# A change to a kernel

A Trainium2 kernel in raw Bass for eight cores. Each change is traced through the code before it is run; then its result is given, and at the end why.

## The inputs

From the reference program:

~~~python
D_MODEL = 1024
BATCH = 1
SEQ = 1024
DEPTH = 1
D_MIX = D_MODEL
ATTN_HEADS = 8
HEAD_DIM = 64
D_ATTN = ATTN_HEADS * HEAD_DIM
D_CONV = D_MIX - D_ATTN
CONV_GROUPS = 8
CONV_K = 31
DILATED_PATTERNS = ((128, 1), (512, 4), (2048, 16))
BLK = 128
D_FF = 2816
D_IN = 3 * D_ATTN + 2 * D_CONV
EPS = 1e-6
kernel_name = "hybrid_dilated_attn_conformer_conv_macaron"
_drawn_inputs = setup_inputs
def setup_inputs(seed: int = 0) -> dict:
    key = jax.random.key(seed)
    ks = jax.random.split(key, 20)
    L = DEPTH
    def nrm(k, shape, scale):
        return jax.random.normal(k, shape, jnp.float32) * scale
    def gain(k, shape):
        return 1.0 + 0.02 * jax.random.normal(k, shape, jnp.float32)
    return {
        "x": jax.random.normal(ks[0], (BATCH, SEQ, D_MODEL), jnp.float32),
        "ffn1_norm": gain(ks[1], (L, D_MODEL)),
        "ffn1_w_gate": nrm(ks[2], (L, D_MODEL, D_FF), D_MODEL ** -0.5),
        "ffn1_w_up": nrm(ks[3], (L, D_MODEL, D_FF), D_MODEL ** -0.5),
        "ffn1_w_down": nrm(ks[4], (L, D_FF, D_MODEL), D_FF ** -0.5),
        "mix_norm": gain(ks[5], (L, D_MODEL)),
        "w_in": nrm(ks[6], (L, D_MODEL, D_IN), D_MODEL ** -0.5),
        "q_norm": gain(ks[7], (L, HEAD_DIM)),
        "k_norm": gain(ks[8], (L, HEAD_DIM)),
        "conv_w": nrm(ks[9], (L, CONV_K, D_CONV), CONV_K ** -0.5),
        "conv_b": nrm(ks[10], (L, D_CONV), 0.02),
        "conv_ln_g": gain(ks[11], (L, D_CONV)),
        "conv_ln_b": nrm(ks[12], (L, D_CONV), 0.02),
        "w_out": nrm(ks[13], (L, D_MIX, D_MODEL), D_MIX ** -0.5),
        "ffn2_norm": gain(ks[14], (L, D_MODEL)),
        "ffn2_w_gate": nrm(ks[15], (L, D_MODEL, D_FF), D_MODEL ** -0.5),
        "ffn2_w_up": nrm(ks[16], (L, D_MODEL, D_FF), D_MODEL ** -0.5),
        "ffn2_w_down": nrm(ks[17], (L, D_FF, D_MODEL), D_FF ** -0.5),
    }
def setup_inputs(seed=0):
    import zlib
    import numpy as np
    out = dict(_drawn_inputs(seed))
    spreads = {}
    factors = {'ffn1_norm': 6.081,
     'mix_norm': 5.854,
     'q_norm': 8.0,
     'k_norm': 8.0,
     'conv_b': 29.312,
     'conv_ln_g': 47.432,
     'conv_ln_b': 56.912,
     'ffn2_norm': 7.826}
    for name, (base, spread) in spreads.items():
        noise = np.random.default_rng([zlib.crc32(name.encode()), seed]).standard_normal(out[name].shape)
        drawn = base * np.exp(spread * noise) if base else spread * noise
        out[name] = __import__('jax').numpy.asarray(drawn.astype(out[name].dtype))
    for name, factor in factors.items():
        out[name] = (out[name] * factor).astype(out[name].dtype)
    return out
~~~

## The kernel

This version passes the check below. Parts that the changes do not touch are left out, as marked.

~~~python
import concourse.bass as bass
from concourse import mybir
from contextlib import ExitStack
F32 = mybir.dt.float32
F32R = mybir.dt.float32r
ALU = mybir.AluOpType
ACT = mybir.ActivationFunctionType
AX = mybir.AxisListType
SBUF = 16512
P = 128
CORES = 8
D = 1024
SEQ = 1024
DT = D // P
FF = 2816
FT = FF // P
CHUNKS = FT // 2
HEADS, DH = 8, 64
PAIRS = HEADS // 2
# ... lines 20 to 23 left out
NQ = P
# ... lines 25 to 39 left out
UNIT = 1024
# ... lines 41 to 46 left out
U_WO = U_V + 4
U_FFN2 = U_WO + DT
UNITS = U_FFN2 + 6 * CHUNKS
WO_ORDER = [4, 5, 6, 0, 1, 7, 2, 3]
def gate_up_unit(c, j):
    return U_FFN2 + (j if c == 0 else 6 * c - 2 + j)
# ... lines 53 to 93 left out
def block_hi_order():
    order = [("front", 0), ("front", 1), ("back", 0), ("back", 1), ("unit", 2), ("unit", 3), ("unit", 4), ("unit", 5), ("key", X_T2),
             ("half", 0), ("key", X_T1), ("half", 1), ("pair", PLAIN), ("s12", PLAIN), ("s34", PLAIN), ("key", X_T3), ("key", X_T4),
             ("a22", PLAIN)]
    for k in range(PLAIN, FT):
        new = k + 1 < FT
        order += [("pair", k + 1), ("a22", k + 1)] if new else []
        order += [("half", k - 1)]
        order += [("s12", k + 1), ("s34", k + 1)] if new else [("half", k)]
    return {block: n + 1 for n, block in enumerate(order)}
def block_lo_order():
    order = [("front", 0), ("front", 1), ("back", 0), ("back", 1), ("unit", 2), ("unit", 3), ("unit", 4), ("unit", 5), ("half", 0),
             ("half", 1), ("key", X_T2), ("pair", PLAIN), ("s12", PLAIN), ("key", X_T1), ("s34", PLAIN), ("key", X_T3), ("key", X_T4),
             ("a22", PLAIN)]
    for k in range(PLAIN, FT):
        if k + 1 < FT:
            order += [("pair", k + 1), ("s12", k + 1), ("s34", k + 1), ("a22", k + 1), ("half", k - 1)]
        else:
            order += [("half", k - 1), ("half", k)]
# ... lines 113 to 115 left out
RAW_BASE = [16 * CHUNKS] * 2 + [16 + 32 * (CHUNKS - 1)] * 2 + [32 * len(range(i, FT, 3)) for i in range(3)] + [0] * 7
def half_done(j):
    c, h = divmod(j, 2)
    return 16 * (c + 1) if c in (0, CHUNKS - 1) else 16 * c + 8 * h + 8
# ... lines 120 to 136 left out
RING = [(U_FFN2 - U_CONV - IN_PLACE + i) % RAW for i in range(RAW)]
RAW_FIRST = [R_TMP, R_AHEAD, R_AHEAD + 1, R_H, RING[0], RING[1], R_H + 1, RING[2], RING[3]]
RAW_CYCLE = [R_TMP, R_H + 2, R_H + 3, R_AHEAD, R_H + 4, R_AHEAD + 1, R_H, RING[0], RING[1], R_H + 1, RING[2], RING[3]]
def slot_tables():
    raw, split = [], []
    for n in range(UNITS):
        m = n - U_FFN2
# ... lines 144 to 147 left out
            raw.append(R_PLACE + n - U_CONV if n < U_CONV + IN_PLACE else (n - U_CONV - IN_PLACE) % RAW)
            split.append((SPLIT_ORDER if n < U_Q else LATER_ORDER)[(n - U_CONV) % SPLIT])
        else:
            first = len(RAW_FIRST)
            raw.append(RAW_FIRST[m] if m < first else RAW_CYCLE[(m - first) % len(RAW_CYCLE)])
            split.append(FREED_ORDER[m % SPLIT_SLOTS])
    return raw, split
RAW_OF, SPLIT_OF = slot_tables()
HEAD_STEPS = [("probs", 0), ("probs", 1), ("weights", U_WO + 4), ("probs", 2), ("weights", U_WO + 5), ("probs", 3),
              ("weights", U_WO + 6), ("weights", U_WO + 7), ("head", 0), ("head", 1), ("weights", U_FFN2), ("head", 2), ("head", 3),
# ... lines 158 to 165 stand in the diff
    return U_Q <= n < U_WO + 4
C_G = {"ffn1": 0, "proj": 8, "ffn2": 16}
C_CW = 24
C_CB = C_CW + 4 * TAPS
C_LG = C_CB + 4
C_LB = C_LG + 4
C_QG = C_LB + 4
C_KG = C_QG + 1
C_N = C_KG + 1
S_NORM, S_ROWS, S_Q, S_K, S_N3, S_MAX, S_SUM, S_INV = 0, 6, 16, 24, 72, 80, 88, 96
S_N = 104
def build(nc, xT, stream, smalls, cols_in, ident_in, table_in, out):
    ctx = ExitStack()
    with ctx:
# ... lines 180 to 200 left out
        sm = at(210848, "sm", [P, S_N])
# ... lines 202 to 204 left out
        ident = at(211360, "ident", [P, P])
# ... lines 206 to 215 left out
        qh = at(98560, "qh", [P, PAIRS, NQ], F32R)
        wh = at(101376, "wh", [P, SPLIT, UNIT], F32R)
        mh = at(134144, "mh", [P, DT, NQ], F32R)
        wl = at(138240, "wl", [P, SPLIT, UNIT], F32R)
        ml = at(171008, "ml", [P, DT, NQ], F32R)
        ql = at(175104, "ql", [P, PAIRS, NQ], F32R)
        y = at(177152, "y", [P, 4, NQ])
        ahead = at(88576, "ahead", [P, AHEAD, UNIT])
        silu_out = at(201728, "silu_out", [P, 4, NQ])
        ps = ctx.enter_context(nc.psum_tensor("ps", [P, 8, 512], F32))
# ... lines 226 to 253 left out
        def split_buf(n, hi):
            s = SPLIT_OF[n]
            if s < SPLIT:
                return (wh if hi else wl)[:, s, :]
            s -= SPLIT
            if s < KH_FREED:
                return flat(kh if hi else kl, 0, UNIT, s * UNIT)
            return flat(xh if hi else xl, 0, UNIT, (s - KH_FREED) * UNIT)
# ... lines 262 to 265 left out
        def key_out(b, hi):
            skip = KT * P - KEYS if b == KT - 1 else 0
            return (kh if hi else kl)[:, :, KOFF[b] + skip:KOFF[b] + P]
# ... lines 269 to 273 left out
        def value_out(i, hi):
            buf = xh if hi else xl
# ... lines 276 to 278 left out
        def value(p, i, hi):
            buf = xh if hi else xl
            return buf[:, 4, p * P:(p + 1) * P] if i == KT - 1 else buf[:, p, i * P:(i + 1) * P]
        def pair_probs(p, hi):
            if p % 2 == 0:
                return flat(xh if hi else xl, 4, 2 * KW, ATT)
            return flat(kh if hi else kl, 0, 2 * KW, PAIRS * KEYS - 2 * KW)
        def turned_probs(n, hi):
            return pair_probs(n // 2, hi).rearrange("p (b e k) -> p b e k", e=2, k=P)[:, :, n % 2, :]
# ... lines 288 to 291 left out
        def score_bank(n):
            return 2 if n % 2 == 0 else 0
        def gated_hi(k, t):
            return kh[:, k % 4, th(t)]
        def gated_lo(k, t):
            return kl[:, k % 4, th(t)]
        STAT_BANK = {"ffn1": 4, "proj": 6}
        SCALE_BANK = {"ffn1": (5, 6), "proj": (7, 6)}
        TAP_BANK = 7
        def gain_in(d):
# ... lines 302 to 307 stand in the diff
        x_in = [[sem(f"x_in{t}_{d}") for d in range(4)] for t in range(2)]
        g_in = sem("g_in")
        c_in = sem("c_in")
        table_there = sem("table_there")
        front_in = [sem(f"front_in{n}") for n in range(2)]
        block_hi = sem("block_hi")
        block_lo = sem("block_lo")
        sums = sem("sums")
        t_raw = sem("t_raw")
        t1_diff = sem("t1_diff")
# ... lines 318 to 327 left out
        norms = {ph: {k: sem(f"{ph}_{k}") for k in
                      ("sq", "acc", "stat", "root", "inv", "kept", "spread", "scale", "along", "hi", "lo0", "lo1")}
# ... lines 330 to 347 left out
        qs = {k: sem(f"q_{k}") for k in ("done", "sq", "sum", "root", "inv", "tok", "turn", "gain", "hi", "lo")}
        ks = {k: sem(f"k_{k}") for k in ("done", "sq", "sum", "root", "inv", "tok", "turn", "hi", "lo")}
        ln = {k: sem(f"ln_{k}") for k in ("mean", "cent", "sq", "var", "root", "inv", "scaled", "out", "hi", "lo")}
# ... lines 351 to 367 left out
        n3 = {k: sem(f"n3_{k}") for k in ("res", "sq", "sum", "root", "inv", "turn", "hi", "lo")}
        f2 = {k: sem(f"f2_{k}") for k in ("gu", "silu", "mul", "turn", "hi", "lo", "down")}
# ... lines 370 to 374 left out
        def wait_lo(eng, n):
            eng.wait_ge(w_lo[owner(n)], sum(owner(m) == owner(n) for m in range(U_CONV, n + 1)))
        def wait_raw(eng, n):
            eng.wait_ge(raw_in[RAW_OF[n]], RAW_BASE[RAW_OF[n]] + 16 * sum(RAW_OF[m] == RAW_OF[n] for m in range(U_CONV, n + 1)))
        def wait_used(eng, n):
# ... lines 380 to 392 left out
            else:
                for c in range(CHUNKS):
                    for j in range(4):
                        if gate_up_unit(c, j) == n:
                            eng.wait_ge(f2["gu"], 4 * c + j + 1)
                    for f in range(2):
                        if down_unit(c, f) == n:
                            eng.wait_ge(f2["down"], 2 * c + f + 1)
# ... lines 401 to 421 left out
        def _(sp):
            def load_unit(n):
# ... lines 424 to 426 left out
                elif RAW_OF[n] == R_TMP:
                    sp.wait_ge(ks["sum"], KT)
                    sp.wait_ge(qs["lo"], 1)
# ... lines 430 to 465 left out
            for t in range(2):
# ... lines 467 to 471 left out
                if t == 0:
                    sp.dma_start(cols[:, :], cols_in).then_inc(c_in, 16)
                    sp.dma_start(ident[:, :], ident_in).then_inc(c_in, 16)
# ... lines 475 to 503 left out
        def _(pool):
            def lo_part(n):
                pool.wait_ge(w_hi, n - U_CONV + 1)
                pool.tensor_tensor(split_buf(n, False), raw_buf(n), split_buf(n, True).bitcast(F32),
                                   ALU.subtract).then_inc(w_lo["pool"], 1)
            for k in range(PLAIN):
                for t in range(2):
                    pool.wait_ge(norms["ffn1"]["along"], t + 1)
                    pool.wait_ge(g_silu[t], k + 1)
                    pool.tensor_tensor(tmp[:, t, :], tmp[:, t, :], along[:, t, :], ALU.mult).then_inc(g_scaled[t], 1)
            def sigmoid_scaled(p):
                pool.wait_ge(norms["proj"]["along"], 1)
                pool.wait_ge(sig_done, p + 1)
                pool.tensor_tensor(tmp[:, p % 2, 0:CONV], tmp[:, p % 2, 0:CONV], along[:, 0, C0:HALF], ALU.mult).then_inc(sig_scaled, 1)
# ... lines 518 to 535 left out
        def _(act):
            def hi_part(n):
                wait_raw(act, n)
                before = last_before(SPLIT_OF, n)
                if before is not None:
                    wait_used(act, before)
                elif SPLIT_OF[n] > SPLIT:
                    act.wait_ge(o_done, PAIRS)
                elif n >= U_FFN2:
                    act.wait_ge(s_done, HEADS)
                elif n < U_CONV + IN_PLACE:
                    wait_product(act, FT - 2, ("P2", "P7")[n - U_CONV])
                elif n < U_CONV + 6:
                    wait_product(act, FT - 1, "P4")
                else:
                    act.wait_ge(down_done, half_done(FT - 3) if n == U_CONV + 6 else 16 * CHUNKS)
                nc.scalar.activation(split_buf(n, True), raw_buf(n), ACT.Copy).then_inc(w_hi, 1)
# ... lines 553 to 618 left out
            def half_hi(j):
                act.wait_ge(raw_in[LANE_HALF + j % 3], 32 * (j // 3 + 1))
                nc.scalar.activation(two(bh, half_slot(j)), two(br, half_slot(j)), ACT.Copy).then_inc(block_hi, 1)
            def turned_hi_x(i, done):
# ... lines 623 to 627 left out
                nc.scalar.activation(xoh[:, i, :, :].rearrange("p a n -> p (a n)"), xraw[:, i, :, :].rearrange("p a n -> p (a n)"),
                                     ACT.Copy).then_inc(block_hi, 1)
            def unit_hi(n):
# ... lines 631 to 633 left out
                else:
                    act.wait_ge(norms["ffn1"]["scale"], 2)
                    wait_up_in(act, 2)
                nc.scalar.activation(two(bh, UNIT_SLOT[n]), two(br, UNIT_SLOT[n]), ACT.Copy).then_inc(block_hi, 1)
# ... lines 638 to 674 left out
            for k in range(PLAIN, FT):
# ... lines 676 to 681 left out
                nc.scalar.activation(tmp[:, 0, :], ps[:, product_bank(k, "P1"), 0:HALF], ACT.Copy).then_inc(p1_read, 1)
# ... lines 683 to 693 left out
                for t in (1, 0):
                    act.wait_ge(g_scaled[t], 2 * k - PLAIN + 1)
                    nc.scalar.activation(tmp[:, t, :], tmp[:, t, :], ACT.Silu).then_inc(g_silu[t], 1)
# ... lines 697 to 699 left out
                nc.scalar.activation(kh[:, k % 4, :], kraw[:, k % 4, :], ACT.Copy).then_inc(act_hi, 1)
# ... lines 701 to 731 left out
            nc.scalar.activation(hq[:, :], flat(ps, 4, D), ACT.Copy).then_inc(hq_ready, 1)
# ... lines 733 to 739 left out
            def k_square(b):
# ... lines 741 to 745 left out
                nc.scalar.activation(flat(tmp, 0, ATT), ps[:, K_BANKS[b], :], ACT.Square,
                                     scale=sm[:, row_column(b):row_column(b) + 1]).then_inc(ks["sq"], 1)
            def k_root(b):
                act.wait_ge(ks["sum"], b + 1)
                nc.scalar.activation(sm[:, k_columns(b)], sm[:, k_columns(b)], ACT.Sqrt, bias=eps_col[:, 0:1],
                                     scale=1.0 / DH).then_inc(ks["root"], 1)
            def k_hi(b):
                act.wait_ge(ks["turn"], b + 1)
                nc.scalar.activation(key_out(b, True), key_turned(b), ACT.Copy, scale=consts[:, C_KG:C_KG + 1]).then_inc(ks["hi"], 1)
            def v_out(n):
# ... lines 756 to 758 left out
                nc.scalar.activation(value_out(i, True), ps[rows, V_BANKS[n], :].rearrange("p (a n) -> p a n", n=P),
                                     ACT.Copy, scale=sm[rows, row_column(i):row_column(i) + 1]).then_inc(v_hi, 1)
            def exponent(n):
                act.wait_ge(s_masked, n + 1)
                nc.scalar.activation(probs(n), probs(n), ACT.Exp, bias=sm[:, S_MAX + n:S_MAX + n + 1], scale=-1.0,
                                     accum_out=sm[:, S_SUM + n:S_SUM + n + 1]).then_inc(s_exp, 1)
# ... lines 765 to 768 left out
            nc.scalar.activation(flat(tmp, 2, ATT), ps[:, 4, :], ACT.Square, scale=sm[:, S_ROWS + KT:S_ROWS + KT + 1]).then_inc(qs["sq"], 1)
# ... lines 770 to 774 left out
            nc.scalar.activation(sm[:, S_Q:S_Q + HEADS], sm[:, S_Q:S_Q + HEADS], ACT.Sqrt, bias=eps_col[:, 0:1],
                                 scale=1.0 / DH).then_inc(qs["root"], 1)
# ... lines 777 to 779 left out
            nc.scalar.activation(qh[:, :, :].rearrange("p a n -> p (a n)"), flat(tmp, 2, ATT), ACT.Copy).then_inc(qs["hi"], 1)
# ... lines 781 to 794 left out
            hi_part(U_WO)
# ... lines 796 to 798 left out
            hi_part(U_WO + 1)
# ... lines 800 to 802 left out
            hi_part(U_WO + 2)
            hi_part(U_WO + 3)
            v_out(1)
            act.wait_ge(ln["scaled"], 4)
            for k in range(4):
                nc.scalar.activation(y[:, k, :], y[:, k, :], ACT.Silu, bias=consts[:, C_LB + k:C_LB + k + 1]).then_inc(ln["out"], 1)
            act.wait_ge(ln["out"], 4)
            nc.scalar.activation(mh[:, 4:8, :], y[:, :, :], ACT.Copy).then_inc(ln["hi"], 1)
# ... lines 811 to 817 left out
            def probs_hi(n):
# ... lines 819 to 821 left out
                nc.scalar.activation(turned_probs(n, True), turned_out(n), ACT.Copy).then_inc(pt_hi, 1)
            def head_hi(n):
# ... lines 824 to 826 left out
                nc.scalar.activation(mh[rows, p, :], ps[rows, 6 + p % 2, e * P:(e + 1) * P], ACT.Copy).then_inc(o_hi, 1)
            for step, n in HEAD_STEPS:
                {"probs": probs_hi, "head": head_hi, "weights": hi_part}[step](n)
            def gain_hi(d):
                act.wait_ge(n3["turn"], d // 4 + 1)
                if d % 4 >= 2:
                    act.wait_ge(n3["lo"], d - 1)
                g = C_G["ffn2"] + d
                nc.scalar.activation(mh[:, gain_place(d), :], gain_in(d), ACT.Copy, scale=consts[:, g:g + 1]).then_inc(n3["hi"], 1)
            for n in range(AFTER_HEADS, AFTER_HEADS + 3):
                hi_part(n)
            for c in range(2):
                if c:
                    hi_part(AFTER_HEADS + 3)
# ... lines 841 to 843 left out
                if c:
                    act.wait_ge(n3["sq"], 1)
                nc.scalar.activation(silu_out[:, :, :].rearrange("p a n -> p (a n)"), hq[:, c * 512:(c + 1) * 512], ACT.Square,
                                     accum_out=sm[:, S_N3 + c:S_N3 + c + 1]).then_inc(n3["sq"], 1)
            act.wait_ge(n3["sum"], 1)
            nc.scalar.activation(sm[:, S_N3 + 3:S_N3 + 4], sm[:, S_N3 + 2:S_N3 + 3], ACT.Sqrt, bias=eps_col[:, 0:1],
                                 scale=1.0 / D).then_inc(n3["root"], 1)
            def turned_hi(c):
                act.wait_ge(f2["turn"], c + 1)
                if c >= 2:
# ... lines 854 to 860 stand in the diff
                act.wait_ge(n3["inv"], 1)
                if c >= 2:
                    act.wait_ge(f2["mul"], c - 1)
                nc.scalar.activation(silu_out[:, 2 * (c % 2):2 * (c % 2) + 2, :].rearrange("p a n -> p (a n)"),
                                     ps[:, c % 2, 0:256], ACT.Silu, scale=sm[:, S_N3 + 4:S_N3 + 5]).then_inc(f2["silu"], 1)
# ... lines 866 to 871 stand in the diff
                if lo_by_pool(n):
                    return
                dve.wait_ge(w_hi, n - U_CONV + 1)
                nc.vector.tensor_tensor(split_buf(n, False), raw_buf(n), split_buf(n, True).bitcast(F32),
                                        ALU.subtract).then_inc(w_lo["dve"], 1)
            def inverse(ph, t):
                m = norms[ph]
                c = slice(3 * t, 3 * t + 3) if ph == "ffn1" or t == 0 else slice(S_ROWS + 2, S_ROWS + KT + 1)
                dve.wait_ge(m["root"], t + 1)
                nc.vector.reciprocal(sm[:, c], sm[:, c]).then_inc(m["inv"], 1)
                if ph == "ffn1":
                    dve.wait_ge(m["inv"], t + 1)
                    nc.vector.scalar_tensor_tensor(out=sm[:, c], in0=ps[:, STAT_BANK[ph], c], scalar=0.0, in1=sm[:, c],
                                                   op0=ALU.is_gt, op1=ALU.mult).then_inc(m["kept"], 1)
            def norm_lo(ph, t, d):
                m, g = norms[ph], C_G[ph] + d
                dve.wait_ge(m["hi"], 8 * t + d + 1)
                out_hi = x_plain(d, t, True) if ph == "ffn1" else xh[:, d, th(t)]
                out_lo = x_plain(d, t, False) if ph == "ffn1" else xl[:, d, th(t)]
                nc.vector.scalar_tensor_tensor(out=out_lo, in0=h[:, d, th(t)], scalar=consts[:, g:g + 1],
                                               in1=out_hi.bitcast(F32), op0=ALU.mult, op1=ALU.subtract).then_inc(m[f"lo{t}"], 1)
            nc.vector.memset(eps_col[:, 0:1], EPS).then_inc(const_ready, 1)
            nc.vector.memset(ones[:, :], 1.0 / ATT).then_inc(const_ready, 1)
            for n in range(2):
                s = UNIT_SLOT[n]
                dve.wait_ge(block_hi, HI["front", n])
                nc.vector.tensor_tensor(bl[:, s, :], br[:, s, :], bh[:, s, :].bitcast(F32), ALU.subtract).then_inc(block_lo, 1)
            dve.wait_ge(g_in, 16)
            for d in range(DT):
                if d == 4:
                    for n in range(2):
                        s = UNIT_SLOT[n] + 1
                        dve.wait_ge(block_hi, HI["back", n])
                        nc.vector.tensor_tensor(bl[:, s, :], br[:, s, :], bh[:, s, :].bitcast(F32), ALU.subtract).then_inc(block_lo, 1)
# ... lines 906 to 910 left out
            for n in (2, 3):
                s = UNIT_SLOT[n]
                dve.wait_ge(block_hi, HI["unit", n])
                nc.vector.tensor_tensor(two(bl, s), two(br, s), two(bh, s).bitcast(F32), ALU.subtract).then_inc(block_lo, 1)
            inverse("ffn1", 0)
            nc.vector.tensor_scalar(negqg[:, :], consts[:, C_QG:C_QG + 1], -(DH ** -0.5), None, ALU.mult)
            def scaled_gate(k, t):
# ... lines 918 to 921 left out
                nc.vector.tensor_tensor(tmp[:, t, :], ps[:, 2 * t, 0:HALF], along[:, t, :], ALU.mult).then_inc(g_read[t], 1)
            def gate_product(k, t):
# ... lines 924 to 927 left out
                nc.vector.tensor_tensor(tmp[:, 2 + t, :], tmp[:, t, :], ps[:, 2 * t + 1, 0:HALF], ALU.mult).then_inc(u_read[t], 1)
            def gated_rest(k, t):
                dve.wait_ge(act_hi, 2 * k + t + 1)
                nc.vector.tensor_tensor(gated_lo(k, t), tmp[:, 2 + t, :], gated_hi(k, t).bitcast(F32), ALU.subtract).then_inc(act_lo, 1)
            def add_down(q):
                c, d, t = DOWN_ORDER[q]
                dve.wait_ge(down_done, q + 1)
                nc.vector.scalar_tensor_tensor(out=h[:, d, th(t)], in0=ps[:, 4 + q % 4, 0:HALF], scalar=0.5, in1=h[:, d, th(t)],
                                               op0=ALU.mult, op1=ALU.add).then_inc(down_added, 1)
            def key_difference():
                nc.vector.tensor_tensor(xraw[:, X_T1, :, :], h[:, 0:4, th(1)], h[:, 0:4, th(0)], ALU.subtract).then_inc(t1_diff, 1)
            def key_gain():
                dve.wait_ge(t1_diff, 1)
                for d in range(4):
                    g = C_G["ffn1"] + d
                    nc.vector.tensor_scalar(xraw[:, X_T1, d, :], xraw[:, X_T1, d, :], consts[:, g:g + 1], None, ALU.mult).then_inc(t_raw, 1)
            def key_sum(i, minus, first, t):
                for d in range(4):
                    g = C_G["ffn1"] + first + d
                    dve.wait_ge(t_raw, (0 if i == X_T2 else 4) + d + 1)
                    nc.vector.scalar_tensor_tensor(out=xraw[:, i, d, :], in0=h[:, first + d, th(t)], scalar=consts[:, g:g + 1],
                                                   in1=xraw[:, minus, d, :], op0=ALU.mult, op1=ALU.subtract).then_inc(t_raw, 1)
            def key_lo(i):
                dve.wait_ge(block_hi, HI["key", i])
                dve.wait_ge(t_raw, 16)
                nc.vector.tensor_tensor(xol[:, i, :, :].rearrange("p a n -> p (a n)"), xraw[:, i, :, :].rearrange("p a n -> p (a n)"),
                                        xoh[:, i, :, :].rearrange("p a n -> p (a n)").bitcast(F32), ALU.subtract).then_inc(block_lo, 1)
            def s1_s2(k):
# ... lines 956 to 964 left out
                nc.vector.tensor_tensor(s2, s1, a11, ALU.subtract).then_inc(sums, 1)
            def s3_s4(k):
# ... lines 967 to 970 left out
                nc.vector.tensor_tensor(s3, a21[:, k % 2, :], a11, ALU.subtract).then_inc(sums, 1)
                dve.wait_ge(sums, 4 * (k - PLAIN) + 2)
                nc.vector.tensor_tensor(s4, a12, s2, ALU.subtract).then_inc(sums, 1)
            def pair_lo(k):
# ... lines 975 to 977 left out
                nc.vector.tensor_tensor(two(bl, s), two(br, s), two(bh, s).bitcast(F32), ALU.subtract).then_inc(block_lo, 1)
            def a22_lo(k):
# ... lines 980 to 982 left out
                nc.vector.tensor_tensor(bl[:, s, :], br[:, s, :], bh[:, s, :].bitcast(F32), ALU.subtract).then_inc(block_lo, 1)
            def sums_lo(k, group):
# ... lines 985 to 987 left out
                nc.vector.tensor_tensor(two(bl, s), two(br, s), two(bh, s).bitcast(F32), ALU.subtract).then_inc(block_lo, 1)
            def half_lo(j):
                s = half_slot(j)
                dve.wait_ge(block_hi, HI["half", j])
                nc.vector.tensor_tensor(two(bl, s), two(br, s), two(bh, s).bitcast(F32), ALU.subtract).then_inc(block_lo, 1)
            def act_rest(k):
                dve.wait_ge(act_hi, PLAIN + k + 1)
                nc.vector.tensor_tensor(kl[:, k % 4, :], kraw[:, k % 4, :], kh[:, k % 4, :].bitcast(F32), ALU.subtract).then_inc(act_lo, 1)
            def unit_lo(n):
                slot = UNIT_SLOT[n]
                dve.wait_ge(block_hi, HI["unit", n])
                nc.vector.tensor_tensor(two(bl, slot), two(br, slot), two(bh, slot).bitcast(F32), ALU.subtract).then_inc(block_lo, 1)
# ... lines 1000 to 1045 left out
            for k in range(PLAIN, FT):
# ... lines 1047 to 1074 left out
                nc.vector.tensor_tensor(far_gate, far_gate, along[:, 1, :], ALU.mult).then_inc(g_scaled[1], 1)
# ... lines 1076 to 1082 left out
                nc.vector.tensor_tensor(near_gate, near_gate, along[:, 0, :], ALU.mult).then_inc(g_scaled[0], 1)
# ... lines 1084 to 1091 left out
                nc.vector.tensor_tensor(near_gate, near_gate, along[:, 0, :], ALU.mult).then_inc(g_scaled[0], 1)
                wait_read(dve, k, "U1")
                nc.vector.tensor_tensor(far_up, far_up, along[:, 1, :], ALU.mult).then_inc(g_scaled[1], 1)
# ... lines 1095 to 1110 left out
                nc.vector.tensor_tensor(kraw[:, k % 4, :], flat(tmp, 0, KEYS), flat(tmp, 2, KEYS), ALU.mult).then_inc(gate_done, 1)
# ... lines 1112 to 1132 left out
            def conv_gate(p):
# ... lines 1134 to 1137 left out
                nc.vector.tensor_tensor(tmp[:, p % 2, 0:CONV], ps[:, 2 * (p % 2), 0:CONV], along[:, 0, C0:HALF], ALU.mult).then_inc(cg_read, 1)
# ... lines 1139 to 1142 left out
            def query_norm():
                dve.wait_ge(qs["root"], 1)
                nc.vector.reciprocal(sm[:, S_Q:S_Q + HEADS], sm[:, S_Q:S_Q + HEADS]).then_inc(qs["inv"], 1)
                dve.wait_ge(qs["inv"], 1)
                nc.vector.tensor_scalar(sm[:, S_Q:S_Q + HEADS], sm[:, S_Q:S_Q + HEADS], sm[:, S_ROWS + KT:S_ROWS + KT + 1], None,
                                        ALU.mult).then_inc(qs["inv"], 1)
                dve.wait_ge(qs["inv"], 2)
                nc.vector.tensor_tensor(qtok[:, :].rearrange("p (a n) -> p a n", n=DH), ps[:, 4, :].rearrange("p (a n) -> p a n", n=DH),
                                        sm[:, S_Q:S_Q + HEADS].unsqueeze(2).to_broadcast([P, HEADS, DH]), ALU.mult).then_inc(qs["tok"], 1)
# ... lines 1152 to 1155 left out
            def key_norm(b):
                dve.wait_ge(ks["root"], b + 1)
                nc.vector.reciprocal(sm[:, k_columns(b)], sm[:, k_columns(b)]).then_inc(ks["inv"], 1)
                dve.wait_ge(ks["inv"], 2 * b + 1)
                nc.vector.tensor_scalar(sm[:, k_columns(b)], sm[:, k_columns(b)], sm[:, row_column(b):row_column(b) + 1], None,
                                        ALU.mult).then_inc(ks["inv"], 1)
# ... lines 1162 to 1164 left out
                if b == 5:
                    dve.wait_ge(ks["turn"], 1)
                nc.vector.tensor_tensor(key_tile(b).rearrange("p (a n) -> p a n", n=DH),
                                        ps[:, K_BANKS[b], :].rearrange("p (a n) -> p a n", n=DH),
                                        sm[:, k_columns(b)].unsqueeze(2).to_broadcast([P, HEADS, DH]), ALU.mult).then_inc(ks["tok"], 1)
            def key_rest(b):
                dve.wait_ge(ks["hi"], b + 1)
                nc.vector.scalar_tensor_tensor(out=key_out(b, False), in0=key_turned(b), scalar=consts[:, C_KG:C_KG + 1],
                                               in1=key_out(b, True).bitcast(F32), op0=ALU.mult, op1=ALU.subtract).then_inc(ks["lo"], 1)
            def linear_unit(p):
# ... lines 1175 to 1178 left out
                nc.vector.tensor_tensor(spread[:, (p % 2) * CONV:(p % 2 + 1) * CONV], tmp[:, p % 2, 0:CONV], ps[:, 2 * (p % 2) + 1, 0:CONV],
                                        ALU.mult).then_inc(glu_done, 1)
# ... lines 1181 to 1194 left out
            for p in range(PAIRS):
# ... lines 1196 to 1198 left out
                for k in range(TAPS):
# ... lines 1200 to 1204 left out
                    if k < 2:
                        if p:
                            dve.wait_ge(tap_done, base)
                        nc.vector.tensor_scalar(total, src, w, consts[:, C_CB + p:C_CB + p + 1] if k == 0 else None,
                                                ALU.mult, *((ALU.add,) if k == 0 else ())).then_inc(tap_done, 1)
                    else:
                        dve.wait_ge(tap_done, base + k - 1)
                        nc.vector.scalar_tensor_tensor(out=y[:, p, :] if k == TAPS - 1 else total, in0=src, scalar=w, in1=total,
                                                       op0=ALU.mult, op1=ALU.add).then_inc(tap_done, 1)
                dve.wait_ge(tap_done, base + TAPS)
                nc.vector.tensor_tensor(y[:, p, :], y[:, p, :], ps[:, TAP_BANK, NQ:2 * NQ], ALU.add).then_inc(tap_done, 1)
            def v_rest(n):
# ... lines 1217 to 1219 left out
                nc.vector.scalar_tensor_tensor(out=value_out(i, False), in0=ps[rows, V_BANKS[n], :].rearrange("p (a n) -> p a n", n=P),
                                               scalar=sm[rows, row_column(i):row_column(i) + 1], in1=value_out(i, True).bitcast(F32),
                                               op0=ALU.mult, op1=ALU.subtract).then_inc(v_lo, 1)
            def masked(n):
                dve.wait_ge(s_done, n + 1)
                if n >= 4:
                    dve.wait_ge(ks["turn"], KT)
                nc.vector.tensor_tensor_reduce(probs(n), flat(ps, score_bank(n), KEYS), table(), 1.0, 3e38, ALU.add, ALU.min,
                                               sm[:, S_MAX + n:S_MAX + n + 1]).then_inc(s_masked, 1)
            def normalised(n):
                dve.wait_ge(s_exp, n + 1)
                nc.vector.reciprocal(sm[:, S_INV + n:S_INV + n + 1], sm[:, S_SUM + n:S_SUM + n + 1]).then_inc(s_inv, 1)
                dve.wait_ge(s_inv, n + 1)
                nc.vector.tensor_scalar(probs(n), probs(n), sm[:, S_INV + n:S_INV + n + 1], None, ALU.mult).then_inc(s_normed, 1)
# ... lines 1234 to 1239 left out
            dve.wait_ge(qs["turn"], 1)
            nc.vector.tensor_scalar(flat(tmp, 2, ATT), ps[:, 5, :], negqg[:, 0:1], None, ALU.mult).then_inc(qs["gain"], 1)
            key_norm(1)
            dve.wait_ge(ln["mean"], 1)
            nc.vector.tensor_tensor(y[:, :, :], y[:, :, :], ps[:, 7, 0:P].unsqueeze(1).to_broadcast([P, 4, P]), ALU.subtract).then_inc(ln["cent"], 1)
            key_sums(2)
            dve.wait_ge(qs["hi"], 1)
            nc.vector.tensor_tensor(ql[:, :, :].rearrange("p a n -> p (a n)"), flat(tmp, 2, ATT),
                                    qh[:, :, :].rearrange("p a n -> p (a n)").bitcast(F32), ALU.subtract).then_inc(qs["lo"], 1)
# ... lines 1249 to 1257 left out
            for k in range(4):
                nc.vector.scalar_tensor_tensor(out=y[:, k, :], in0=y[:, k, :], scalar=consts[:, C_LG + k:C_LG + k + 1], in1=rstd[:, :],
                                               op0=ALU.mult, op1=ALU.mult).then_inc(ln["scaled"], 1)
# ... lines 1261 to 1271 left out
            for n in range(4):
                softmax(2 * n)
                softmax(2 * n + 1)
                if n == 0:
                    dve.wait_ge(ln["hi"], 1)
                    nc.vector.tensor_tensor(ml[:, 4:8, :], y[:, :, :], mh[:, 4:8, :].bitcast(F32), ALU.subtract).then_inc(ln["lo"], 1)
                if n < 2:
                    v_rest(n + 3)
            normalised(HEADS - 1)
            v_rest(5)
            def probs_lo(n):
                dve.wait_ge(pt_hi, n + 1)
                nc.vector.tensor_tensor(turned_probs(n, False), turned_out(n), turned_probs(n, True).bitcast(F32),
                                        ALU.subtract).then_inc(pt_lo, 1)
            def head_lo(n):
                p, e = n // 2, n % 2
                rows = slice(DH * e, DH * e + DH)
# ... lines 1289 to 1308 stand in the diff
                nc.vector.scalar_tensor_tensor(out=ml[:, gain_place(d), :], in0=gain_in(d), scalar=consts[:, g:g + 1],
                                               in1=mh[:, gain_place(d), :].bitcast(F32),
                                               op0=ALU.mult, op1=ALU.subtract).then_inc(n3["lo"], 1)
            dve.wait_ge(n3["sq"], 2)
            nc.vector.tensor_tensor(sm[:, S_N3 + 2:S_N3 + 3], sm[:, S_N3:S_N3 + 1], sm[:, S_N3 + 1:S_N3 + 2], ALU.add).then_inc(n3["sum"], 1)
            lo_part(AFTER_HEADS + 3)
            dve.wait_ge(n3["root"], 1)
            nc.vector.reciprocal(sm[:, S_N3 + 4:S_N3 + 5], sm[:, S_N3 + 3:S_N3 + 4]).then_inc(n3["inv"], 1)
            def turned_lo(c):
                s = slice(2 * (c % 2), 2 * (c % 2) + 2)
# ... lines 1319 to 1325 stand in the diff
                dve.wait_ge(f2["silu"], c + 1)
                if c >= 2:
                    dve.wait_ge(f2["turn"], c - 1)
                nc.vector.scalar_tensor_tensor(out=y[:, s, :].rearrange("p a n -> p (a n)"), in0=ps[:, c % 2, 256:512],
                                               scalar=sm[:, S_N3 + 4:S_N3 + 5], in1=silu_out[:, s, :].rearrange("p a n -> p (a n)"),
                                               op0=ALU.mult, op1=ALU.mult).then_inc(f2["mul"], 1)
# ... lines 1332 to 1337 stand in the diff
                                               op0=ALU.mult, op1=ALU.add).then_inc(out_ready, 1)
        @block.tensor
        def _(pe):
            def three(o, lhs_hi, lhs_lo, rhs_hi, rhs_lo, start, stop):
                nc.tensor.matmul(o, lhs_hi, rhs_hi, start=start, stop=False)
                nc.tensor.matmul(o, lhs_hi, rhs_lo, start=False, stop=False)
                return nc.tensor.matmul(o, lhs_lo, rhs_hi, start=False, stop=stop)
            def norm_stats(ph, t):
                m, bank = norms[ph], STAT_BANK[ph]
                pe.wait_ge(m["acc"], 7 * (t + 1))
# ... lines 1348 to 1355 left out
            def norm_scales(ph, t):
                m = norms[ph]
                pe.wait_ge(m["spread"], t + 1)
                for b, o in enumerate(BOFF):
                    mm = nc.tensor.transpose(ps[:, SCALE_BANK[ph][t], o:o + P], (spread1 if ph == "ffn1" else spread)[:, t * 384 + b * P:t * 384 + (b + 1) * P], ident[:, :])
                mm.then_inc(m["scale"], 1)
            def column(bank, n, keys, midway=None):
                width = keys.stop - keys.start
                for d in range(DT):
# ... lines 1365 to 1367 left out
                    mm = three(ps[:, bank, 0:width], split_buf(n, True)[:, c], split_buf(n, False)[:, c], xh[:, d, keys], xl[:, d, keys],
                               d == 0, d == DT - 1)
                return mm
            def plain(n, t, d):
                s = slice(d % 4 * P, (d % 4 + 1) * P)
                slot = UNIT_SLOT[n] + d // 4
                return three(ps[:, 2 * t + n % 2, 0:HALF], bh[:, slot, s], bl[:, slot, s], x_plain(d, t, True), x_plain(d, t, False),
                             d == 0, d == DT - 1)
            pe.wait_ge(block_lo, LO["front", 1])
            for t in range(2):
                for d in range(DT):
                    if t == 0 and d == DT // 2:
                        pe.wait_ge(block_lo, LO["back", 1])
                    pe.wait_ge(norms["ffn1"][f"lo{t}"], d + 1)
# ... lines 1382 to 1416 left out
            def down(q):
                c, d, t = DOWN_ORDER[q]
                j, s = 2 * c + d // 4, slice(d % 4 * P, (d % 4 + 1) * P)
                pe.wait_ge(block_lo, LO["half", j])
                if c == 0:
                    pe.wait_ge(act_lo, 3 + t)
                else:
                    pe.wait_ge(act_lo, PLAIN + 2 * c + 2)
                if q >= 4:
                    pe.wait_ge(down_added, q - 3)
                for f in range(2):
                    slot = half_slot(j) + f
                    mm = three(ps[:, 4 + q % 4, 0:HALF], bh[:, slot, s], bl[:, slot, s], gated_hi(2 * c + f, t), gated_lo(2 * c + f, t),
                               f == 0, f == 1)
                mm.then_inc(down_done, 1)
# ... lines 1432 to 1474 left out
            for p in range(PAIRS):
# ... lines 1476 to 1479 left out
                if p == 0:
                    for d in range(DT):
# ... lines 1482 to 1488 left out
                        if d == 2:
                            pe.wait_ge(down_added, 16 * CHUNKS)
# ... lines 1491 to 1531 left out
            def k_turn(b):
# ... lines 1533 to 1535 left out
                if b == 5:
                    pe.wait_ge(ks["lo"], 1)
                for p in range(PAIRS):
                    mm = nc.tensor.transpose(ps[:, TURNED_BANKS[b], p * P:(p + 1) * P], key_tile(b)[:, p * P:(p + 1) * P], ident[:, :])
                mm.then_inc(ks["turn"], 1)
            everything = range(DT)
# ... lines 1542 to 1546 left out
            mm.then_inc(qs["turn"], 1)
# ... lines 1548 to 1561 left out
            def v_tile(n, ds=everything):
# ... lines 1563 to 1565 left out
                if n == 1:
                    pe.wait_ge(ks["lo"], 2)
# ... lines 1568 to 1579 left out
            def scores(p):
                pe.wait_ge(qs["lo"], 1)
                pe.wait_ge(ks["lo"], KT)
# ... lines 1583 to 1609 left out
            def turn(n):
# ... lines 1611 to 1630 left out
            def project_out(i, halves=(0, 1)):
                m, n = WO_ORDER[i], U_WO + i
                wait_lo(pe, n)
                if m >= 4:
                    pe.wait_ge(ln["lo"], 1)
                else:
                    pe.wait_ge(o_lo, 2 * (m + 1))
                if i == 0:
                    pe.wait_ge(ks["lo"], KT)
                for c in halves:
                    s = slice(c * 512, (c + 1) * 512)
                    mm = three(ps[:, 4 + c, :], mh[:, m, :], ml[:, m, :], split_buf(n, True)[:, s], split_buf(n, False)[:, s],
# ... lines 1643 to 1647 left out
            turn(0)
            turn(1)
            project_out(0)
            turn(2)
            project_out(1)
            turn(3)
# ... lines 1654 to 1656 left out
            turn(4)
            turn(5)
            project_out(3)
            turn(6)
            def turn_residual(c):
                pe.wait_ge(pt_lo, HEADS)
                pe.wait_ge(n3["res"], c + 1)
                for d in range(4 * c, 4 * c + 4):
                    mm = nc.tensor.transpose(gain_in(d), hq[:, d * P:(d + 1) * P], ident[:, :])
                mm.then_inc(n3["turn"], 1)
            project_out(4)
            turn(7)
# ... lines 1669 to 1677 left out
            def gate_up(c, ds):
                for d in ds:
                    if c == 0:
                        pe.wait_ge(n3["lo"], d + 1)
                    n, s = gate_up_unit(c, d // 2), slice((d % 2) * 512, (d % 2 + 1) * 512)
                    if d % 2 == 0:
                        wait_lo(pe, n)
                    i = gain_place(d)
                    mm = three(ps[:, c % 2, :], mh[:, i, :], ml[:, i, :], split_buf(n, True)[:, s], split_buf(n, False)[:, s], d == 0, d == DT - 1)
                    if d % 2:
                        mm.then_inc(f2["gu"], 1)
            def turn_gated(c):
                pe.wait_ge(f2["mul"], c + 1)
                if c >= 2:
                    pe.wait_ge(f2["lo"], c - 1)
# ... lines 1693 to 1709 stand in the diff
                    gate_up(c, range(2))
                    turn_residual(1)
                    gate_up(c, range(2, 4))
                else:
                    gate_up(c, range(4))
                    turn_gated(c - 1)
# ... lines 1716 to 1722 stand in the diff
    import concourse.bacc as bacc
    from concourse.bass_utils import run_bass_kernel_spmd
    w = {k: np.asarray(v) for k, v in inputs.items()}
    def columns(m):
        return m.reshape(DT, P, -1, P).transpose(2, 1, 0, 3).reshape(-1, P, UNIT)
    def rows(m):
        return m.reshape(DT // 2, 2, P, ATT).transpose(0, 2, 1, 3).reshape(DT // 2, P, UNIT)
    w_in = w["w_in"][0]
    g, u, d = columns(w["ffn1_w_gate"][0]), columns(w["ffn1_w_up"][0]), w["ffn1_w_down"][0].reshape(FT, P, UNIT)
    units = [x for c in range(CHUNKS) for x in (g[2 * c], u[2 * c], g[2 * c + 1], u[2 * c + 1], d[2 * c], d[2 * c + 1])]
# ... lines 1733 to 1740 left out
    gate, up, down = w["ffn2_w_gate"][0], w["ffn2_w_up"][0], w["ffn2_w_down"][0].reshape(FT, P, UNIT)
    for c in range(CHUNKS):
        both = np.concatenate([gate[:, 256 * c:256 * c + 256], up[:, 256 * c:256 * c + 256]], axis=1)
        units += list(rows(both))
        if c:
            units += [down[2 * c - 2], down[2 * c - 1]]
    units += [down[FT - 2], down[FT - 1]]
# ... lines 1748 to 1757 left out
    ident = np.eye(P, dtype=np.float32)
    x = w["x"][0]
    maps, queries = [], []
    for core in range(CORES):
# ... lines 1762 to 1774 left out
        count = sum(((pos[None, :] >= 0) & (dist >= 0) & (dist <= window) & (dist % step == 0)).astype(int)
                    for window, step in ((128, 1), (512, 4), (2048, 16)))
        table = np.where(count > 0, -np.log(np.maximum(count, 1)), -NEG).astype(np.float32)
        arrays = {"xT": xc.T.reshape(DT, P, KEYS).transpose(1, 0, 2), "stream": stream, "smalls": smalls, "cols": cols, "ident": ident,
# ... lines 1779 to 1787 left out
    for core in range(CORES):
        res[0, queries[core]] = r.results[core]["out"]
    return res
~~~

## The check

Each version is built for the chip and then run in the instruction-level simulator with its race detector on. The run must end, and the outputs must be finite and agree with the reference within bounds. A version can fail by a data race, a semaphore race, a deadlock, NaN or inf, wrong values, a read of memory that it has not written, or a refusal by the build. The simulator fills memory that was never written with NaN and refuses most reads of bytes that still belong to an earlier tile. The race detector takes semaphore waits and drains, with what follows from them, as order. Queue order serves between TensorE's matmuls and transposes, except in the row-tile case below; on another engine it does not order a compute instruction's write after an earlier compute instruction's read, whatever the distance. It also counts as data races, when nothing orders them, two engines on one PSUM bank and 32-partition quadrant, reads included; two matmuls from different row tiles of one tiling mode into one bank and quadrant; and two Pool instructions in which different Q7 cores both read or both write the same 16 partitions, the cores being counted from each operand's start partition. A wait on an engine's compute instruction covers its earlier compute instructions. Most reads of SBUF or PSUM bytes last written under another tensor's name are refused, padding included.

## Change 1, to the kernel above

~~~diff
--- before.py
+++ after.py
@@ -158,8 +158,8 @@
               ("probs", 4), ("probs", 5), ("weights", U_FFN2 + 1), ("probs", 6), ("weights", U_FFN2 + 2), ("probs", 7),
               ("weights", U_FFN2 + 3), ("head", 4), ("head", 5), ("weights", U_FFN2 + 4), ("weights", U_FFN2 + 5), ("head", 6), ("head", 7)]
 AFTER_HEADS, BEFORE_FUNCTION = U_FFN2 + 6, U_FFN2 + 10
-BEFORE_SILU = [10, 13, 20, 28] + [min(6 * c + 11, 6 * CHUNKS) for c in range(4, CHUNKS)]
-BEFORE_TURN = [11, 18, 25, 32] + [min(6 * c + 14, 6 * CHUNKS) for c in range(4, CHUNKS)]
+BEFORE_SILU = [10, 13, 20, 28, 35, 39] + [min(6 * c + 7, 6 * CHUNKS) for c in range(6, CHUNKS)]
+BEFORE_TURN = [11, 18, 25, 32, 38, 42] + [min(6 * c + 9, 6 * CHUNKS) for c in range(6, CHUNKS)]
 def last_before(table, n):
     return max((m for m in range(n) if table[m] == table[n]), default=None)
 def lo_by_pool(n):
@@ -302,6 +302,11 @@
             return ps[:, (2, 6)[d // 4] + d % 2, (d % 4 // 2) * P:(d % 4 // 2 + 1) * P]
         def gain_place(d):
             return (d + 4) % DT
+        def last_half(f, up):
+            o = 2 * P * f + P * up
+            return ps[:, (CHUNKS - 1) % 2, o:o + P]
+        def last_turned(f):
+            return ps[:, 2 + (CHUNKS - 1) % 2, f * P:(f + 1) * P]
         V_BANKS = (7, 0, 7, 6, 7, 6)
         K_BANKS = (0, 1, 2, 3, 6, 4)
         TURNED_BANKS = (5, 0, 1, 2, 3, 5)
@@ -854,7 +859,7 @@
                     act.wait_ge(f2["down"], 2 * (c - 1))
                 nc.scalar.activation(qh[:, 2 * (c % 2):2 * (c % 2) + 2, :].rearrange("p a n -> p (a n)"),
                                      ps[:, 2 + c % 2, 0:256], ACT.Copy).then_inc(f2["hi"], 1)
-            for c in range(CHUNKS):
+            for c in range(CHUNKS - 1):
                 for n in units_before_silu(c):
                     hi_part(n)
                 act.wait_ge(f2["gu"], 4 * c + 4)
@@ -866,6 +871,16 @@
                 for n in units_before_turn(c):
                     hi_part(n)
                 turned_hi(c)
+            for n in range(U_FFN2 + BEFORE_TURN[CHUNKS - 2], UNITS):
+                hi_part(n)
+            act.wait_ge(f2["mul"], CHUNKS - 2)
+            for f in range(2):
+                act.wait_ge(f2["gu"], 4 * (CHUNKS - 1) + f + 1)
+                nc.scalar.activation(silu_out[:, f, :], last_half(f, 0), ACT.Silu, scale=sm[:, S_N3 + 4:S_N3 + 5]).then_inc(f2["silu"], 1)
+                act.wait_ge(f2["turn"], CHUNKS + f)
+                if f == 0:
+                    act.wait_ge(f2["down"], 2 * (CHUNKS - 2))
+                nc.scalar.activation(qh[:, f, :], last_turned(f), ACT.Copy).then_inc(f2["hi"], 1)
         @block.vector
         def _(dve):
             def lo_part(n):
@@ -1289,20 +1304,20 @@
                 dve.wait_ge(o_hi, 2 * p + 2)
                 nc.vector.tensor_tensor(ml[rows, p, :], ps[rows, 6 + p % 2, e * P:(e + 1) * P], mh[rows, p, :].bitcast(F32),
                                         ALU.subtract).then_inc(o_lo, 1)
-            for step, n in HEAD_STEPS:
+            for step, n in HEAD_STEPS[:-3] + HEAD_STEPS[-2:] + HEAD_STEPS[-3:-2]:
                 {"probs": probs_lo, "head": head_lo, "weights": lo_part}[step](n)
             dve.wait_ge(hq_ready, 1)
             def residual(c):
                 dve.wait_ge(wo_half, c + 1)
                 s = slice(c * 512, (c + 1) * 512)
                 nc.vector.tensor_tensor(hq[:, s], ps[:, 4 + c, :], hq[:, s], ALU.add).then_inc(n3["res"], 1)
+            residual(0)
             lo_part(AFTER_HEADS)
-            residual(0)
-            lo_part(AFTER_HEADS + 1)
             for d in range(DT):
                 if d == 2:
                     residual(1)
                 if d == 4:
+                    lo_part(AFTER_HEADS + 1)
                     lo_part(AFTER_HEADS + 2)
                 dve.wait_ge(n3["hi"], d + 1)
                 g = C_G["ffn2"] + d
@@ -1319,7 +1334,7 @@
                 dve.wait_ge(f2["hi"], c + 1)
                 nc.vector.tensor_tensor(ql[:, s, :].rearrange("p a n -> p (a n)"), ps[:, 2 + c % 2, 0:256],
                                         qh[:, s, :].rearrange("p a n -> p (a n)").bitcast(F32), ALU.subtract).then_inc(f2["lo"], 1)
-            for c in range(CHUNKS):
+            for c in range(CHUNKS - 1):
                 for n in units_before_silu(c):
                     lo_part(n)
                 s = slice(2 * (c % 2), 2 * (c % 2) + 2)
@@ -1332,6 +1347,15 @@
                 for n in units_before_turn(c):
                     lo_part(n)
                 turned_lo(c)
+            for n in range(U_FFN2 + BEFORE_TURN[CHUNKS - 2], UNITS):
+                lo_part(n)
+            dve.wait_ge(f2["turn"], CHUNKS - 2)
+            for f in range(2):
+                dve.wait_ge(f2["silu"], CHUNKS + f)
+                nc.vector.scalar_tensor_tensor(out=y[:, f, :], in0=last_half(f, 1), scalar=sm[:, S_N3 + 4:S_N3 + 5], in1=silu_out[:, f, :],
+                                               op0=ALU.mult, op1=ALU.mult).then_inc(f2["mul"], 1)
+                dve.wait_ge(f2["hi"], CHUNKS + f)
+                nc.vector.tensor_tensor(ql[:, f, :], last_turned(f), qh[:, f, :].bitcast(F32), ALU.subtract).then_inc(f2["lo"], 1)
             for c in range(2):
                 dve.wait_ge(f2["down"], 2 * CHUNKS - 1 + c)
                 nc.vector.scalar_tensor_tensor(out=hq[:, c * 512:(c + 1) * 512], in0=ps[:, 6 + c, :], scalar=0.5, in1=hq[:, c * 512:(c + 1) * 512],
@@ -1693,17 +1717,38 @@
                 for f in range(2):
                     mm = nc.tensor.transpose(ps[:, 2 + c % 2, f * P:(f + 1) * P], y[:, 2 * (c % 2) + f, :], ident[:, :])
                 mm.then_inc(f2["turn"], 1)
+            def gate_up_half(f, ds):
+                c = CHUNKS - 1
+                for d in ds:
+                    n = gate_up_unit(c, d // 2)
+                    if d % 2 == 0:
+                        wait_lo(pe, n)
+                    i = gain_place(d)
+                    hi, lo = (split_buf(n, high)[:, (d % 2) * 512:(d % 2 + 1) * 512].rearrange("p (a n) -> p a n", n=2 * P)[:, :, f * P:(f + 1) * P]
+                              for high in (True, False))
+                    mm = three(ps[:, c % 2, 2 * P * f:2 * P * (f + 1)].rearrange("p (a n) -> p a n", n=P), mh[:, i, :], ml[:, i, :], hi, lo,
+                               d == 0, d == DT - 1)
+                if ds[-1] == DT - 1:
+                    mm.then_inc(f2["gu"], 1)
+            def turn_gated_half(f):
+                pe.wait_ge(f2["mul"], CHUNKS + f)
+                if f == 0:
+                    pe.wait_ge(f2["lo"], CHUNKS - 2)
+                nc.tensor.transpose(last_turned(f), y[:, f, :], ident[:, :]).then_inc(f2["turn"], 1)
             def down(c):
-                pe.wait_ge(f2["lo"], c + 1)
                 last = c == CHUNKS - 1
-                for half, f in ((0, 0), (0, 1), (1, 0), (1, 1)) if last else ((0, 0), (1, 0), (0, 1), (1, 1)):
+                if not last:
+                    pe.wait_ge(f2["lo"], c + 1)
+                for half, f in ((0, 0), (1, 0), (0, 1), (1, 1)):
+                    if last:
+                        pe.wait_ge(f2["lo"], CHUNKS + f)
                     n, s = down_unit(c, f), slice(half * 512, (half + 1) * 512)
                     wait_lo(pe, n)
                     mm = three(ps[:, 6 + half, :], qh[:, 2 * (c % 2) + f, :], ql[:, 2 * (c % 2) + f, :],
                                split_buf(n, True)[:, s], split_buf(n, False)[:, s], c == 0 and f == 0, last and f == 1)
                     if (f if last else half) == 1:
                         mm.then_inc(f2["down"], 1)
-            for c in range(CHUNKS):
+            for c in range(CHUNKS - 1):
                 if c >= 2:
                     pe.wait_ge(f2["mul"], c - 1)
                 if c == 0:
@@ -1716,7 +1761,14 @@
                 gate_up(c, range(4, DT))
                 if c:
                     down(c - 1)
-            turn_gated(CHUNKS - 1)
+            pe.wait_ge(f2["mul"], CHUNKS - 2)
+            gate_up_half(0, everything)
+            turn_gated(CHUNKS - 2)
+            gate_up_half(1, range(6))
+            turn_gated_half(0)
+            gate_up_half(1, range(6, DT))
+            down(CHUNKS - 2)
+            turn_gated_half(1)
             down(CHUNKS - 1)
 def kernel(**inputs):
     import numpy as np
~~~

### Trace

1. Hunks, in order.
 - `BEFORE_SILU`/`BEFORE_TURN`: how many FFN2 units are split before each Silu and each turned copy.
 - `last_half`, `last_turned`: PSUM views for chunk 10. CHUNKS = 11, so these are bank 0 at 256f + 128·up, and bank 2 at 128f.
 - ACT: the loop stops at chunk 9, then comes a tail with leftover `hi_part` calls and two half steps on `silu_out`, `qh`, `f2["silu"]`, `f2["hi"]`.
 - DVE head section: the last `lo_part` moves behind heads 6 and 7. `residual(0)` moves ahead of `lo_part(AFTER_HEADS)`, and `lo_part(AFTER_HEADS + 1)` moves to d == 4.
 - DVE tail: two half steps on `y`, `ql`, `f2["mul"]`, `f2["lo"]`.
 - PE: `gate_up_half`, `turn_gated_half`, a changed `down`, and a new closing sequence.

2. Tables. The new values are 35, 39 and then 6c+7 (43, 49, 55, 61, 66), against the old 6c+11. The turn table has 38, 42 and then 45, 51, 57, 63, 66. Could a needed unit be missing? `gate_up(c)` for c > 0 ends at unit 6c+1, so Silu(c) needs a count of 6c+2, and 6c+7 exceeds it. `turn_gated(c)` follows `gate_up(c+1, range(4))`, which reads up to 6c+5, so a count of 6c+6 is enough and 6c+9 covers it. At c = 9, `turn_gated(9)` now follows a full `gate_up_half(0)`, which reads up to unit 61. That needs a count of 62, and the table has 63. No starvation.

3. Tail `hi_part` calls for units 63, 64 and 65. They come before the first half Silu. Can they wait on work that itself needs that Silu? `wh` holds 8 slots by its byte range (32768/4096), and more are freed in kh and xh. An earlier user of a slot is therefore unit 57 or lower, and units 56 and 57 are `down(8)`. PE issues that inside its chunk 9 trip, before the new tail. Closed.

4. DVE order. `HEAD_STEPS[:-3]` ends with weights U_FFN2+4, then heads 6 and 7, and then `HEAD_STEPS[-3:-2]`, which is weights U_FFN2+5. Units +6, +7 and +8 follow in ascending order, so the counts in `wait_lo` still name the right units. `residual(0)` waits on `wo_half`, a PE result that needs `o_lo`; heads 6 and 7 now come earlier. For `gate_up(0, ...)` PE needs units +0 to +3, which are split long before. The calls of `gain_hi` are in lines left out, but the printed `gain_hi` waits on `n3["turn"]` and on lo counts issued earlier. No cycle appears in the printed lines.

5. Shapes of `gate_up_half`. A 512-column half-unit holds 256 gate columns and then 256 up columns. `rearrange(..., n=2 * P)` gives [P, 2, 256], and the slice f*P gives [P, 2, 128]. The output is 256 columns of bank 0 seen as [P, 2, 128], with gate at 256f and up at 256f+128. `last_half(f, 0)` and `last_half(f, 1)` match. The output fits one bank, and PE may write PSUM.

6. Accumulation. Half 0 runs its 24 matmuls to the end, then half 1 opens with start at d = 0. The Trainium skill's PSUM page says the first-matmul flag clears written bits of the whole bank on the quadrants touched, but not data. Half 0 is complete by then, so its values survive. No wrong sums come from this.

7. Counts. After chunk 9: gu 40, silu 10, mul 10, turn 10, hi 10, lo 10, down 20 once `down(9)` is done. The halves give gu 41 and 42, silu 11 and 12, mul 11 and 12, turn 11 and 12, hi and lo 11 and 12. ACT waits for 4·10+f+1, which is 41 then 42. DVE waits silu 11+f and PE waits mul 11+f. `down(10)` waits lo 11 and 12. Its increments at f == 1 for each half give 21 and 22, and the final DVE loop waits for 21 and 22. All are reached.

8. Bank 2. `turn_gated_half(0)` waits lo 9, so the chunk 8 readers are finished. `turn_gated_half(1)` waits mul 12. DVE issues that multiply after the subtract of f = 0, which waited for hi 11, and a wait on an instruction covers its earlier ones. Both readers of `last_turned(0)` are done before the second transpose writes bank 2. `qh[:, 0]` waits down 18, which covers `down(8)`. `y` waits turn 9 and `silu_out` waits mul 9. These places hold.

9. Bank 0. PE runs:
 `gate_up_half(0, everything)`, `turn_gated(CHUNKS - 2)`, `gate_up_half(1, range(6))`, `turn_gated_half(0)`.
 The first raises gu to 41. ACT then passes `act.wait_ge(f2["gu"], 4 * (CHUNKS - 1) + f + 1)` and reads `last_half(0, 0)`, bank 0 columns 0 to 127, all partitions. What keeps PE out of bank 0 during that read?
 - `turn_gated(9)` waits mul 10 and lo 8, both produced by work on earlier chunks; neither follows ACT's Silu 11.
 - `gate_up_half(1, range(6))` has only `wait_lo` on units 58 to 60, already met for half 0.
 - The first wait that follows Silu 11 is mul 11 in `turn_gated_half(0)`, which comes after 18 matmuls into bank 0 columns 256 to 511.
 So PE's writes and ACT's read of bank 0 have no order, in either direction.

10. The same holds for DVE. After silu 11 it reads `last_half(0, 1)`, bank 0 columns 128 to 255, and increments mul to 11. The same 18 matmuls are not ordered against this read. Do disjoint columns help? The Trainium skill's PSUM page states that two engines on one bank and quadrant collide even at disjoint columns, and the check counts exactly this as a data race.

11. Second half. ACT waits gu 42 and PE's last matmuls into bank 0 are then complete; ACT's and DVE's reads follow one another through silu 12. No further access from PE to bank 0 exists. This part is ordered.

12. Weighing. Tables, counts, slots, shapes and bank 2 close. The split of the last chunk into halves puts both halves in bank 0 while ACT and DVE consume the first half and PE accumulates the second. No printed wait separates them, and left-out lines lie outside this tail. Values might well be right, but the forecast is a reported PSUM bank conflict, that is, a data race.

Verdict before the run: it fails with a data race (chance of passing: 4 in 100).

### Result

The version failed with a data race.

~~~text
PsumBankConflict: PSUM bank conflict (core 0): Activation READ(ps) and the earlier PE WRITE(ps) both use PSUM bank 0, partitions 0-31, and nothing orders them: the earlier instruction is PE instruction #4145 and engine Activation is only synchronized with PE instructions through #4127.
Prior Instruction I-9276 :  PE Matmult out=[dt.float32@ps_set+256:[[4096, 128], [1, 256]]] in=[dt.float32r@kh_60_set+640:[[2816, 128], [256, 2], [1, 128]], dt.float32r@ml_85_set+128:[[1024, 128], [1, 128]]] start_tensor_calc=False stop_tensor_calc=False tile_size=(128, 128) tile_position=(0, 0) 
Current Instruction I-1667 : ACT Activation wait:S[f2_gu]>=41 out=[dt.float32@silu_out_89_set:[[512, 128], [1, 128]]] in=[dt.float32@ps_set:[[4096, 128], [1, 128]], 0, dt.float32@sm_66_set+76:[[104, 128], [1, 1]], 0] func=ActivationFunctionType.Silu  update:S[f2_silu]++1
~~~

## Trying a fix

Step 9 found this. Activation's Silu, released by `f2_gu>=41`, reads `last_half(0, 0)` in bank 0; PE #4145 writes columns 256 onward there for half 1, while ACT knows PE only through #4127. Half 1 needs another bank: bank 1 is free once `turn_gated(CHUNKS - 2)` has waited for mul 10.

~~~diff
--- before.py
+++ after.py
@@ -305,5 +305,5 @@
         def last_half(f, up):
             o = 2 * P * f + P * up
-            return ps[:, (CHUNKS - 1) % 2, o:o + P]
+            return ps[:, (CHUNKS - 1 + f) % 2, o:o + P]
         def last_turned(f):
             return ps[:, 2 + (CHUNKS - 1) % 2, f * P:(f + 1) * P]
@@ -1727,5 +1727,5 @@
                     hi, lo = (split_buf(n, high)[:, (d % 2) * 512:(d % 2 + 1) * 512].rearrange("p (a n) -> p a n", n=2 * P)[:, :, f * P:(f + 1) * P]
                               for high in (True, False))
-                    mm = three(ps[:, c % 2, 2 * P * f:2 * P * (f + 1)].rearrange("p (a n) -> p a n", n=P), mh[:, i, :], ml[:, i, :], hi, lo,
+                    mm = three(ps[:, (c + f) % 2, 2 * P * f:2 * P * (f + 1)].rearrange("p (a n) -> p a n", n=P), mh[:, i, :], ml[:, i, :], hi, lo,
                                d == 0, d == DT - 1)
                 if ds[-1] == DT - 1:
~~~

Half 0 stays in bank 0, which PE never writes again; half 1 goes to bank 1 after PE's wait for mul 10, which follows the Silu and multiply of chunk 9. Writer and readers move together, and no count or extra space is added. The remaining risk is a second fault behind the first, in the tail's bank 2, the leftover units or the moved head steps; the printed waits appear to cover those. Chance of passing: 88 in 100.

The patched version passed the check.

The patched version passed; it was not run on a chip. That confirms bank 1 for half 1, with writer and readers moved together. The patch cures the fault: it adds no wait and gives up no part of the change, so PE may still fill half 1 while ACT and DVE read half 0. The two edits ran only together. The bank 2 transposes need no mending, as mul 12 orders them.

## Why change 1 failed

The check and the Trainium skill's PSUM page decide it: two engines on one bank and quadrant need order, disjoint columns or not. Before the change a chunk filled its bank whole, ACT read it only after gu reached `4 * c + 4`, the next chunk went to the other bank through `c % 2`, and PE waited for mul `c - 1` before it came back.

A chip would be harmed on overlap: the page measures collision errors and wrong reads. Not run here.

The trace in hindsight. Steps 9 and 10 decided it. The named write is the last of the 18 counted, d = 5. The result confirms the ACT pair; the DVE pair of step 10 stands in the same unordered window but was not reported, and the separate banks remove it too. Step 4 leaned on left-out calls of `gain_hi`. Step 3 took its slot distance from a byte range, with the table lines left out. The patched version supports both in the simulator.

To carry over. When one accumulation is split into halves so that other engines can consume the first early, check that the halves lie in different PSUM banks or in different 32-partition quadrants, or that a wait on those readers stands before the second half's first matmul; disjoint columns of one bank do not separate them.
